# A change to a kernel

A Trainium2 kernel in Tile. Each change is traced through the code before it is run; then its result is given, and at the end why.

## The inputs

From the reference program:

~~~python
D_MODEL = 2048
BATCH = 1
SEQ = 256
DEPTH = 2
N_MIXERS = 2
N_CONV_LAYERS = (DEPTH + 1) // 2
N_GLA_LAYERS = DEPTH // 2
CONV_WIDTH = 31
GLA_HEADS = 4
GLA_DK = D_MODEL // 2
GLA_DV = D_MODEL
GLA_HEAD_K = GLA_DK // GLA_HEADS
GLA_HEAD_V = GLA_DV // GLA_HEADS
GLA_GATE_RANK = 16
GLA_GATE_TAU = 16.0
GLA_CHUNK = 64
GLA_IN_WIDTH = 2 * GLA_DK + 2 * GLA_DV + GLA_GATE_RANK
D_FF = -(-8 * D_MODEL // (3 * 256)) * 256
N_MOD = 6
EPS = 1e-6
kernel_name = "hybrid_conformerconv_gla_sandwich_adaln"
_drawn_inputs = setup_inputs
def setup_inputs(seed: int = 0) -> dict:
    key = jax.random.key(seed)
    ks = iter(jax.random.split(key, 32))
    D = D_MODEL
    def nrm(shape, scale):
        return jax.random.normal(next(ks), shape, jnp.float32) * scale
    def gain(shape):
        return 1.0 + nrm(shape, 0.02)
    return {
        "x": nrm((BATCH, SEQ, D), 1.0),
        "c": nrm((BATCH, D), 1.0),
        "w_ada": nrm((DEPTH, D, N_MOD * D), D ** -0.5),
        "b_ada": nrm((DEPTH, N_MOD * D), 0.02),
        "pre_mix_g": gain((DEPTH, D)),
        "post_mix_g": gain((DEPTH, D)),
        "pre_ffn_g": gain((DEPTH, D)),
        "post_ffn_g": gain((DEPTH, D)),
        "conv_w_pw1": nrm((N_CONV_LAYERS, D, 2 * D), D ** -0.5),
        "conv_b_pw1": nrm((N_CONV_LAYERS, 2 * D), 0.02),
        "conv_w_dw": nrm((N_CONV_LAYERS, CONV_WIDTH, D), CONV_WIDTH ** -0.5),
        "conv_b_dw": nrm((N_CONV_LAYERS, D), 0.02),
        "conv_ln_g": gain((N_CONV_LAYERS, D)),
        "conv_ln_b": nrm((N_CONV_LAYERS, D), 0.02),
        "conv_w_pw2": nrm((N_CONV_LAYERS, D, D), D ** -0.5),
        "conv_b_pw2": nrm((N_CONV_LAYERS, D), 0.02),
        "gla_w_in": nrm((N_GLA_LAYERS, D, GLA_IN_WIDTH), D ** -0.5),
        "gla_w_gate_up": nrm((N_GLA_LAYERS, GLA_GATE_RANK, GLA_DK), GLA_GATE_RANK ** -0.5),
        "gla_b_gate": nrm((N_GLA_LAYERS, GLA_DK), 0.02),
        "gla_norm_g": gain((N_GLA_LAYERS, GLA_DV)),
        "gla_w_out": nrm((N_GLA_LAYERS, GLA_DV, D), GLA_DV ** -0.5),
        "ffn_w_in": nrm((DEPTH, D, 2 * D_FF), D ** -0.5),
        "ffn_w_out": nrm((DEPTH, D_FF, D), D_FF ** -0.5),
    }
def setup_inputs(seed=0):
    import zlib
    import numpy as np
    out = dict(_drawn_inputs(seed))
    spreads = {}
    factors = {'post_mix_g': 3.116,
     'post_ffn_g': 3.977,
     'conv_b_pw1': 4.207,
     'conv_ln_g': 3.003,
     'gla_b_gate': 8.0,
     'gla_norm_g': 179.471,
     'conv_ln_b': 4.084,
     'conv_b_pw2': 2.7}
    for name, (base, spread) in spreads.items():
        noise = np.random.default_rng([zlib.crc32(name.encode()), seed]).standard_normal(out[name].shape)
        drawn = base * np.exp(spread * noise) if base else spread * noise
        out[name] = __import__('jax').numpy.asarray(drawn.astype(out[name].dtype))
    for name, factor in factors.items():
        out[name] = (out[name] * factor).astype(out[name].dtype)
    return out
~~~

## The kernel

This version passes the check below.

~~~python
from contextlib import ExitStack
import concourse.bass as bass
import concourse.tile as tile
from concourse import mybir
from concourse._compat import with_exitstack
F32 = mybir.dt.float32
F32R = mybir.dt.float32r
I8 = mybir.dt.int8
AF = mybir.ActivationFunctionType
ALU = mybir.AluOpType
PSUM = bass.MemoryType.PSUM
P = 128
D = 2048
KD = D // P
T = 256
FF = 5632
KF = FF // P
KH = KF // 2
WIDTH = 31
PAD = WIDTH - 1
HEADS = 4
DK = 1024
KK = DK // P
RANK = 16
EPS = 1e-6
GROUP = 4
TILE = 16
HALF = 8
POOL_TILES = 4
ADA_LATER = -200
SH1, SC1, GT1, SH2, SC2, GT2 = range(6)
PE_CHUNKS = (GT1, SC2, SH2)
PW1_GROUP = 2
def block_order(obs, kt, group):
    head, rest = obs[:group], obs[group:]
    return [(ob, k) for k in range(kt) for ob in head] + [(ob, k) for ob in rest for k in range(kt)]
PW1_OBS = [ob for i in range(KD) for ob in (i, KD + i)]
AQK_OBS = [2 * KK] + [ob for h in range(HEADS) for ob in (2 * h, 2 * h + 1, KK + 2 * h, KK + 2 * h + 1)]
def ffn_in_obs(half):
    return [ob for i in range(half * KH, (half + 1) * KH) for ob in (i, KF + i)]
ORDERS = {
    "pw1": block_order(PW1_OBS, KD, PW1_GROUP),
    "pw2": block_order(list(range(KD)), KD, GROUP),
    "aqk": block_order(AQK_OBS, KD, GROUP),
    "v": [(4 * g + j, k) for g in range(4) for k in range(KD) for j in range(4)],
    "r": block_order(list(range(KD)), KD, 0),
    "wo": block_order(list(range(KD)), KD, 0),
}
for _l in range(2):
    ORDERS[f"in{_l}0"] = block_order(ffn_in_obs(0), KD, GROUP)
    ORDERS[f"in{_l}1"] = block_order(ffn_in_obs(1), KD, 0)
    for _h in range(2):
        ORDERS[f"out{_l}{_h}"] = block_order(list(range(KD)), KH, 0)
def spread(main, extra):
    out, done = [], 0
    for i, m in enumerate(main):
        out.append(m)
        want = (i + 1) * len(extra) // len(main)
        out.extend(extra[done:want])
        done = want
    return out
def tile_order():
    def w(name):
        return [("w", name, i) for i in range(len(ORDERS[name]) // TILE)]
    def ada(layer, *chunks):
        return [("ada", layer, c * KD + i) for c in chunks for i in range(KD)]
    def adap(*chunks):
        return [("adap", PE_CHUNKS.index(c), k) for c in chunks for k in range(KD)]
    pw1, pw2 = w("pw1"), w("pw2")
    late = adap(*PE_CHUNKS)
    order = ada(0, SC1)
    order[2:2] = [("par", 0, 0)]
    order[4:4] = [("x", 0, 0)]
    shift = ada(0, SH1)
    order += shift[:4] + pw1[:1] + shift[4:10] + pw1[1:PW1_GROUP] + shift[10:]
    order += spread(pw1[PW1_GROUP:], late[:26]) + late[26:40]
    order += spread(pw2[:8], late[40:]) + pw2[8:]
    ffn0 = w("in00") + w("out00") + w("in01") + w("out01")
    order += spread(ffn0, ada(0, GT2) + ada(1, SC1, SH1, GT1) + [("masks", 0, 0)])
    order += w("aqk") + w("v")
    order += spread(w("r") + w("wo"), ada(1, SC2, SH2))
    order += spread(w("in10") + w("out10") + w("in11"), ada(1, GT2)) + w("out11")
    return order
COLS = {}
_at = 0
for _name, _n in [
    ("pre_mix_g", 2 * KD), ("post_mix_g", 2 * KD), ("pre_ffn_g", 2 * KD), ("post_ffn_g", 2 * KD),
    ("conv_b_pw1", 2 * KD), ("conv_b_dw", KD), ("conv_ln_g", KD), ("conv_ln_b", KD), ("conv_b_pw2", KD),
    ("gla_norm_g", KD), ("gla_b_gate", KK), ("b_ada", 2 * 6 * KD),
]:
    COLS[_name] = (_at, _n)
    _at += _n
NCOLS = _at
@with_exitstack
def trunk(ctx: ExitStack, tc: tile.TileContext, a: dict, out: bass.AP):
    nc = tc.nc
    const = ctx.enter_context(tc.tile_pool(name="const", bufs=1))
    rawp = ctx.enter_context(tc.tile_pool(name="rawp", bufs=5))
    hip = ctx.enter_context(tc.tile_pool(name="hip", bufs=4))
    lop = ctx.enter_context(tc.tile_pool(name="lop", bufs=4))
    tmp = ctx.enter_context(tc.tile_pool(name="tmp", bufs=2))
    ps = ctx.enter_context(tc.tile_pool(name="ps", bufs=4, space=PSUM))
    ps2 = ctx.enter_context(tc.tile_pool(name="ps2", bufs=1, space=PSUM))
    ones = const.tile([P, P], F32, tag="ones", name="ones")
    nc.vector.memset(ones, 1.0)
    crow = rawp.tile([P, D], F32, tag="raw", name="crow")
    nc.sync.dma_start(out=crow[:1, :], in_=a["c"])
    cc = const.tile([P, KD], F32, tag="cc", name="cc")
    nc.sync.dma_start(out=cc, in_=a["ccol"])
    ident = const.tile([P, P], F32, tag="ident", name="ident")
    x = const.tile([P, KD, T], F32, tag="x", name="x")
    par = const.tile([P, NCOLS], F32, tag="par", name="par")
    masks = const.tile([P, 8, P], I8, tag="masks", name="masks")
    cb = const.tile([P, D], F32, tag="cb", name="cb")
    for j in range(4):
        s = slice(j * 512, (j + 1) * 512)
        pc = ps.tile([P, 512], F32, tag="mm", name=f"cb{j}")
        nc.tensor.matmul(pc, ones[:1, :], crow[:1, s], start=True, stop=True)
        nc.scalar.activation(out=cb[:, s], in_=pc, func=AF.Silu)
    nc.scalar.activation(out=cc, in_=cc, func=AF.Silu)
    def col(name, i):
        return par[:, COLS[name][0] + i : COLS[name][0] + i + 1]
    def cols(name, i, n):
        return par[:, COLS[name][0] + i : COLS[name][0] + i + n]
    inv_d = const.tile([P, 1], F32, tag="inv_d", name="inv_d")
    nc.vector.memset(inv_d, 1.0 / D)
    two_d = const.tile([P, 1], F32, tag="two_d", name="two_d")
    nc.vector.memset(two_d, 2.0 / D)
    inv_e = const.tile([P, 1], F32, tag="inv_e", name="inv_e")
    nc.vector.memset(inv_e, HEADS / D)
    mhalf = const.tile([P, 2], F32, tag="mhalf", name="mhalf")
    nc.vector.memset(mhalf, -0.5)
    mod = const.tile([P, 2 * 6 * KD], F32, tag="mod", name="mod")
    der = const.tile([P, 8, KD], F32, tag="der", name="der")
    h_hi = const.tile([P, KD, T], F32R, tag="h_hi", name="h_hi")
    h_lo = const.tile([P, KD, T], F32R, tag="h_lo", name="h_lo")
    y = const.tile([P, KD, T], F32, tag="y", name="y")
    s_y = const.tile([P, T], F32, tag="s_y", name="s_y")
    s_z = const.tile([P, T], F32, tag="s_z", name="s_z")
    s_xz = const.tile([P, T], F32, tag="s_xz", name="s_xz")
    s_xx = const.tile([P, T], F32, tag="s_xx", name="s_xx")
    order = tile_order()
    ahead = 3
    state = {"next": 0, "emitted": 0, "used": 0}
    halves = {}
    waiting = []
    def modcol(layer, n, k=1):
        at = layer * 6 * KD + n
        return mod[:, at : at + k]
    def chunk_done(layer, chunk):
        m = modcol(layer, chunk * KD, KD)
        kinds = {SC1: (0, "pre_mix_g"), GT1: (1, "post_mix_g"), SC2: (2, "pre_ffn_g"), GT2: (3, "post_ffn_g")}
        if chunk in kinds:
            kind, g = kinds[chunk]
            nc.vector.scalar_tensor_tensor(
                out=der[:, layer * 4 + kind, :], in0=m, scalar=1.0 if kind in (0, 2) else 0.0,
                in1=cols(g, layer * KD, KD), op0=ALU.add, op1=ALU.mult,
            )
    rows = {}
    def ada_rows(raw, n, k):
        if k == 0:
            rows[n] = ps2.tile([P, 512], F32, tag="ss", name=f"ada{n}")
        for j in range(4):
            nc.tensor.matmul(
                rows[n][32 * j : 32 * j + 1, :], cc[:, k : k + 1], raw[:, j * 512 : (j + 1) * 512],
                start=k == 0, stop=k == KD - 1,
            )
        if k < KD - 1:
            return
        got = rows.pop(n)
        flat = rawp.tile([P, TILE * P], F32, tag="raw", name=f"flat{n}")
        for j in range(4):
            r = slice(32 * j, 32 * j + 1)
            if j % 2:
                nc.vector.tensor_copy(flat[:1, j * 512 : (j + 1) * 512], got[r, :])
            else:
                nc.scalar.copy(flat[:1, j * 512 : (j + 1) * 512], got[r, :])
        pc = ps2.tile([P, 512], F32, tag="ss", name=f"adac{n}")
        for b in range(KD):
            nc.tensor.matmul(
                pc[:, b : b + 1], flat[:1, b * P : (b + 1) * P], ones[:1, 0:1],
                start=True, stop=True,
            )
        chunk = PE_CHUNKS[n]
        nc.vector.tensor_tensor(
            out=modcol(0, chunk * KD, KD), in0=pc[:, :KD], in1=cols("b_ada", chunk * KD, KD), op=ALU.add
        )
        chunk_done(0, chunk)
    def run_waiting(upto):
        while waiting and waiting[0][0] <= upto:
            waiting.pop(0)[1]()
    def pump_one():
        kind, name, i = order[state["next"]]
        state["next"] += 1
        if kind == "x":
            nc.sync.dma_start(out=x, in_=a["x"])
            return
        if kind == "par":
            nc.sync.dma_start(out=par, in_=a["par"])
            nc.sync.dma_start(out=ident, in_=a["ident"])
            return
        raw = rawp.tile([P, TILE * P], F32, tag="raw", name=f"raw{state['next']}")
        if kind == "masks":
            mv = raw[:, : 8 * P].rearrange("p (m n) -> p m n", m=8)
            nc.sync.dma_start(out=mv, in_=a["masks"])
            nc.vector.tensor_copy(masks, mv)
            return
        if kind == "adap":
            nc.sync.dma_start(out=raw, in_=a["w_ada_d"][name, i])
            waiting.append((state["emitted"], lambda: ada_rows(raw, name, i)))
            return
        if kind == "ada":
            nc.sync.dma_start(out=raw, in_=a["w_ada"][name, i])
            with tc.high_priority(offset=0 if (name, i // KD) in ((0, SC1), (0, SH1)) else ADA_LATER):
                nc.vector.scalar_tensor_tensor(
                    out=raw, in0=raw, scalar=1.0, in1=cb, op0=ALU.mult, op1=ALU.mult, accum_out=modcol(name, i)
                )
            if i % KD == KD - 1 or (name, i // KD) == (0, SH1):
                first = i if i // KD == SH1 and name == 0 else i - KD + 1
                m = modcol(name, first, i + 1 - first)
                nc.vector.tensor_tensor(
                    out=m, in0=m, in1=cols("b_ada", name * 6 * KD + first, i + 1 - first), op=ALU.add
                )
                if i % KD == KD - 1:
                    chunk_done(name, i // KD)
            if (name, i // KD) == (0, SH1):
                modulate(i % KD, rbx, 0, 0, SH1)
            return
        nc.sync.dma_start(out=raw, in_=a[name][i])
        on_pool = name in ("pw1", "pw2") or (name in ("in00", "in10", "aqk") and i < POOL_TILES)
        eng = nc.gpsimd if on_pool else nc.vector
        for j in range(2):
            part = raw[:, j * HALF * P : (j + 1) * HALF * P]
            hi = hip.tile([P, HALF * P], F32R, tag="hi", name=f"hi{state['emitted']}")
            lo = lop.tile([P, HALF * P], F32R, tag="lo", name=f"lo{state['emitted']}")
            nc.scalar.copy(hi, part)
            eng.tensor_tensor(out=lo, in0=part, in1=hi.bitcast(F32), op=ALU.subtract)
            halves[state["emitted"]] = (hi, lo)
            state["emitted"] += 1
    def pump(upto):
        while state["emitted"] <= upto and state["next"] < len(order):
            if len(waiting) > 2:
                waiting.pop(0)[1]()
            pump_one()
    def next_half():
        i = state["used"]
        state["used"] += 1
        pump(i + ahead)
        run_waiting(i)
        return halves.pop(i)
    def product(name, kts, act, on_done, step=None):
        live = {}
        for idx, (ob, k) in enumerate(ORDERS[name]):
            if idx % HALF == 0:
                w_hi, w_lo = next_half()
            if ob not in live:
                live[ob] = [ps.tile([P, 512], F32, tag="mm", name=f"{name}_{ob}")[:, :T], 0]
            acc, n = live[ob]
            s = slice((idx % HALF) * P, (idx % HALF + 1) * P)
            x_hi, x_lo = act(k)
            nc.tensor.matmul(acc, w_hi[:, s], x_hi, start=n == 0, stop=False)
            nc.tensor.matmul(acc, w_hi[:, s], x_lo, start=False, stop=False)
            nc.tensor.matmul(acc, w_lo[:, s], x_hi, start=False, stop=n == kts - 1)
            live[ob][1] = n + 1
            if n == kts - 1:
                live.pop(ob)
                on_done(ob, acc)
                if step is not None:
                    step()
    def h_act(k):
        return h_hi[:, k, :], h_lo[:, k, :]
    def sum_sq(ssp, sq, w, first, last):
        for t in range(2):
            nc.tensor.matmul(
                ssp[:, t : t + 1], sq[:, t * P : (t + 1) * P], w,
                start=first and t == 0, stop=last, skip_group_check=True,
            )
    def new_ss(name):
        return ps2.tile([P, 512], F32, tag="ss", name=name)[:, :2]
    def power(src, name):
        r = tmp.tile([P, 2], F32, tag="r1", name=f"{name}_r1", bufs=4)
        nc.gpsimd.tensor_tensor(out=r, in0=src, in1=mhalf, op=ALU.pow)
        return r
    def spread_one(r, name):
        dg = tmp.tile([P, 2, P], F32, tag="dg", name=f"{name}_dg", bufs=2)
        nc.vector.tensor_tensor(
            out=dg,
            in0=ident.unsqueeze(1).to_broadcast([P, 2, P]),
            in1=r.unsqueeze(2).to_broadcast([P, 2, P]),
            op=ALU.mult,
        )
        return dg.rearrange("p a b -> p (a b)")
    def spread_tokens(rs, name):
        rb = ps2.tile([P, 512], F32, tag="rb", name=f"{name}_rb")[:, : len(rs) * T]
        for j, r in enumerate(rs):
            nc.tensor.matmul(rb[:, j * T : (j + 1) * T], ones, spread_one(r, f"{name}{j}"), start=True, stop=True)
        return rb
    def rstd(ssp, name):
        r0 = tmp.tile([P, 2], F32, tag="r0", name=f"{name}_r0", bufs=4)
        nc.vector.tensor_scalar(out=r0, in0=ssp, scalar1=EPS, scalar2=None, op0=ALU.add)
        return spread_tokens([power(r0, name)], name)
    def new_sq(name):
        return tmp.tile([P, T], F32, tag="sq", name=name, bufs=3)
    def split(src, hi, lo):
        nc.scalar.copy(hi, src)
        nc.vector.tensor_tensor(out=lo, in0=src, in1=hi.bitcast(F32), op=ALU.subtract)
    def modulate(k, rb, layer, kind, chunk):
        t = tmp.tile([P, T], F32, tag="t", name=f"mt{layer}{kind}{k}", bufs=4)
        sh = modcol(layer, chunk * KD + k)
        nc.vector.scalar_tensor_tensor(
            out=t, in0=x[:, k, :], scalar=der[:, layer * 4 + kind, k : k + 1], in1=rb, op0=ALU.mult, op1=ALU.mult
        )
        nc.scalar.activation(out=h_hi[:, k, :], in_=t, func=AF.Identity, bias=sh)
        nc.vector.scalar_tensor_tensor(
            out=h_lo[:, k, :], in0=t, scalar=sh, in1=h_hi[:, k, :].bitcast(F32), op0=ALU.add, op1=ALU.subtract
        )
    def grow(total, term, first):
        if first:
            nc.vector.tensor_copy(total, term)
        else:
            nc.vector.tensor_tensor(out=total, in0=total, in1=term, op=ALU.add)
    def square_into(total, src, name, first, **kw):
        if first:
            nc.scalar.activation(out=total, in_=src, func=AF.Square, **kw)
            return
        sq = new_sq(name)
        nc.scalar.activation(out=sq, in_=src, func=AF.Square, **kw)
        nc.vector.tensor_tensor(out=total, in0=total, in1=sq, op=ALU.add)
    def gather_x(ob, name):
        square_into(s_xx, x[:, ob, :], f"{name}_x{ob}", ob == 0)
    def gather(ob, name, yo, **kw):
        z = y[:, ob, :]
        aa = der[:, kw.pop("kind"), ob : ob + 1]
        square_into(s_y, yo, f"{name}_y{ob}", ob == 0, **{k: v for k, v in kw.items() if k == "bias"})
        nc.vector.tensor_scalar(
            out=z, in0=yo, scalar1=kw.get("bias", 0.0), scalar2=aa, op0=ALU.add, op1=ALU.mult
        )
        if kw.get("last"):
            return
        if ob == 0:
            nc.vector.tensor_tensor(out=s_xz, in0=z, in1=x[:, ob, :], op=ALU.mult)
        else:
            t = tmp.tile([P, T], F32, tag="t", name=f"{name}_xz{ob}", bufs=4)
            nc.vector.tensor_tensor(out=t, in0=z, in1=x[:, ob, :], op=ALU.mult)
            nc.vector.tensor_tensor(out=s_xz, in0=s_xz, in1=t, op=ALU.add)
        square_into(s_z, z, f"{name}_z{ob}", ob == 0)
    def junction(name, layer, kind, chunk):
        mm = ps2.tile([P, 512], F32, tag="ss", name=f"{name}_m")[:, :8]
        sum_sq(mm[:, :2], s_y, inv_d, True, True)
        sum_sq(mm[:, 2:4], s_xx, inv_d, False, True)
        sum_sq(mm[:, 4:6], s_xz, two_d, False, True)
        sum_sq(mm[:, 6:8], s_z, inv_d, False, True)
        r0 = tmp.tile([P, 2], F32, tag="r0", name=f"{name}_r0", bufs=4)
        nc.vector.tensor_scalar(out=r0, in0=mm[:, :2], scalar1=EPS, scalar2=None, op0=ALU.add)
        ry = power(r0, f"{name}y")
        m = tmp.tile([P, 6], F32, tag="m", name=f"{name}_ms", bufs=1)
        nc.vector.tensor_copy(m, mm[:, 2:8])
        rb = ps2.tile([P, 512], F32, tag="rb", name=f"{name}_rb")
        nc.tensor.matmul(rb[:, :T], ones, spread_one(ry, f"{name}y"), start=True, stop=True)
        e = tmp.tile([P, 2], F32, tag="r0", name=f"{name}_e", bufs=4)
        for t in range(2):
            c = slice(t, t + 1)
            nc.vector.tensor_scalar(
                out=e[:, c], in0=m[:, 4 + t : 5 + t], scalar1=ry[:, c], scalar2=m[:, 2 + t : 3 + t],
                op0=ALU.mult, op1=ALU.add,
            )
        for t in range(2):
            c = slice(t, t + 1)
            nc.vector.tensor_scalar(
                out=e[:, c], in0=e[:, c], scalar1=ry[:, c], scalar2=m[:, c], op0=ALU.mult, op1=ALU.add
            )
        nc.vector.tensor_scalar(out=e, in0=e, scalar1=0.0, scalar2=EPS, op0=ALU.max, op1=ALU.add)
        rx = power(e, f"{name}x")
        def renew(k, n):
            yv, xv = y[:, k : k + n, :], x[:, k : k + n, :]
            nc.vector.tensor_tensor(
                out=yv, in0=yv, in1=rb[:, :T].unsqueeze(1).to_broadcast([P, n, T]), op=ALU.mult
            )
            nc.vector.tensor_tensor(out=xv, in0=xv, in1=yv, op=ALU.add)
        renew(0, 1)
        nc.tensor.matmul(rb[:, T:], ones, spread_one(rx, f"{name}x"), start=True, stop=True)
        pump(state["used"])
        run_waiting(state["used"])
        renew(1, 1)
        for k in range(KD):
            modulate(k, rb[:, T:], layer, kind, chunk)
            if k % 2 == 0 and k + 2 < KD:
                renew(k + 2, 2)
    ssx = None
    pump(-1)
    while order[state["next"]][0] != "w" and order[state["next"]] != ("ada", 0, SH1 * KD):
        pump_one()
    ssx = new_ss("ssx")
    for k in range(KD):
        sq = new_sq(f"x_sq{k}")
        nc.scalar.square(sq, x[:, k, :])
        sum_sq(ssx, sq, inv_d, k == 0, k == KD - 1)
    rbx = rstd(ssx, "nx")
    with tc.tile_pool(name="conv", bufs=1) as cv:
        dw = cv.tile([P, KD, WIDTH], F32, tag="dw", name="dw")
        nc.sync.dma_start(out=dw, in_=a["dw"])
        uc = cv.tile([P, KD, T], F32, tag="uc", name="uc")
        up = [cv.tile([P, PAD + T], F32, tag=f"up{i}", name=f"up{i}") for i in range(4)]
        for u in up:
            nc.vector.memset(u[:, :PAD], 0.0)
        w128 = cv.tile([P, P], F32, tag="w128", name="w128")
        nc.vector.memset(w128, 1.0 / P)
        base = cv.tile([P, T], F32, tag="base", name="base")
        stat = {}
        first = {}
        diag = cv.tile([P, WIDTH, P], F32, tag="diag", name="diag")
        for w in range(WIDTH):
            nc.scalar.activation(out=diag[:, w, :], in_=ident, func=AF.Copy, scale=dw[:, KD - 1, w : w + 1])
        def conv_stats(b):
            if b == 0:
                pb = ps2.tile([P, 512], F32, tag="rb", name="pbase")[:, :T]
                nc.tensor.matmul(pb, w128, uc[:, 0, :], start=True, stop=True)
                nc.scalar.copy(base, pb)
            sq = y[:, b, :]
            if b < KD - 1:
                nc.gpsimd.tensor_tensor(out=uc[:, b, :], in0=uc[:, b, :], in1=base, op=ALU.subtract)
            nc.scalar.square(sq, uc[:, b, :])
        def conv_sums(b):
            if b == 0:
                stat["ps"] = ps2.tile([P, 512], F32, tag="rb", name="lstat")[:, :4]
            sum_sq(stat["ps"][:, :2], uc[:, b, :], inv_d, b == 0, b == KD - 1)
            sum_sq(stat["ps"][:, 2:], y[:, b, :], inv_d, False, b == KD - 1)
        def conv_done(ob, acc):
            b = ob % KD
            if ob < KD:
                xa = cv.tile([P, T], F32, tag="xa", name=f"xa{b}", bufs=2)
                nc.scalar.activation(out=xa, in_=acc, func=AF.Identity, bias=col("conv_b_pw1", b))
                first[b] = xa
                return
            xa = first.pop(b)
            sg = cv.tile([P, T], F32, tag="sg", name=f"sg{b}", bufs=2)
            nc.scalar.activation(out=sg, in_=acc, func=AF.Sigmoid, bias=col("conv_b_pw1", ob))
            u = up[b % 4]
            nc.gpsimd.tensor_tensor(out=u[:, PAD:], in0=xa, in1=sg, op=ALU.mult)
            ca = ps2.tile([P, 512], F32, tag="acc", name=f"ca{b}", bufs=2)[:, :T]
            bias = col("conv_b_dw", b)
            if b == KD - 1:
                for w in range(WIDTH):
                    nc.tensor.matmul(ca, diag[:, w, :], u[:, w : w + T], start=w == 0, stop=w == PAD)
                nc.vector.scalar_tensor_tensor(
                    out=uc[:, b, :], in0=ca, scalar=bias, in1=base, op0=ALU.add, op1=ALU.subtract
                )
                return
            for w in range(WIDTH):
                cw = dw[:, b, w : w + 1]
                if w == 0:
                    nc.scalar.activation(out=ca, in_=u[:, w : w + T], func=AF.Identity, scale=cw, bias=bias)
                else:
                    nc.vector.scalar_tensor_tensor(
                        out=ca, in0=u[:, w : w + T], scalar=cw, in1=ca, op0=ALU.mult, op1=ALU.add
                    )
            nc.scalar.copy(uc[:, b, :], ca)
            conv_stats(b)
        product("pw1", KD, h_act, conv_done)
        for b in range(KD - 2):
            conv_sums(b)
        run_waiting(state["used"])
        while order[state["next"]][0] == "adap":
            pump_one()
            if len(waiting) > 2:
                waiting.pop(0)[1]()
        run_waiting(state["used"])
        conv_sums(KD - 2)
        conv_stats(KD - 1)
        conv_sums(KD - 1)
        m = tmp.tile([P, 4], F32, tag="lm", name="lm", bufs=1)
        nc.vector.tensor_copy(m, stat["ps"])
        v = tmp.tile([P, 2], F32, tag="r0", name="l_v", bufs=4)
        nc.vector.tensor_tensor(out=v, in0=m[:, :2], in1=m[:, :2], op=ALU.mult)
        nc.vector.tensor_tensor(out=v, in0=m[:, 2:], in1=v, op=ALU.subtract)
        nc.vector.tensor_scalar(out=v, in0=v, scalar1=0.0, scalar2=EPS, op0=ALU.max, op1=ALU.add)
        rl = power(v, "nl")
        mr = tmp.tile([P, 2], F32, tag="r0", name="l_mr", bufs=4)
        nc.vector.scalar_tensor_tensor(out=mr, in0=m[:, :2], scalar=-1.0, in1=rl, op0=ALU.mult, op1=ALU.mult)
        both = spread_tokens([rl, mr], "nl")
        for k in range(KD):
            g = col("conv_ln_g", k)
            t = tmp.tile([P, T], F32, tag="t", name=f"lt{k}", bufs=4)
            nc.vector.scalar_tensor_tensor(
                out=t, in0=uc[:, k, :], scalar=g, in1=both[:, :T], op0=ALU.mult, op1=ALU.mult
            )
            nc.vector.scalar_tensor_tensor(out=t, in0=both[:, T:], scalar=g, in1=t, op0=ALU.mult, op1=ALU.add)
            nc.scalar.activation(out=t, in_=t, func=AF.Silu, bias=col("conv_ln_b", k))
            split(t, h_hi[:, k, :], h_lo[:, k, :])
        def pw2_done(ob, acc):
            gather_x(ob, "p")
            gather(ob, "p", acc, kind=1, bias=col("conv_b_pw2", ob))
        product("pw2", KD, h_act, pw2_done)
    def ffn(layer):
        with tc.tile_pool(name=f"ffn{layer}", bufs=1) as fp:
            m_hi = fp.tile([P, KH, T], F32R, tag="m_hi", name=f"m_hi{layer}")
            m_lo = fp.tile([P, KH, T], F32R, tag="m_lo", name=f"m_lo{layer}")
            for half in range(2):
                gates = {}
                def in_done(ob, acc):
                    if ob < KF:
                        g = tmp.tile([P, T], F32, tag="t", name=f"g{layer}{ob}", bufs=4)
                        nc.scalar.activation(out=g, in_=acc, func=AF.Silu)
                        gates[ob] = g
                        return
                    i = ob - KF
                    g = gates.pop(i)
                    nc.vector.tensor_tensor(out=g, in0=acc, in1=g, op=ALU.mult)
                    split(g, m_hi[:, i - half * KH, :], m_lo[:, i - half * KH, :])
                product(f"in{layer}{half}", KD, h_act, in_done)
                def out_done(ob, acc):
                    yo = y[:, ob, :]
                    if half == 0:
                        nc.scalar.copy(yo, acc)
                        if layer == 0:
                            gather_x(ob, f"f{layer}")
                        return
                    nc.vector.tensor_tensor(out=yo, in0=acc, in1=yo, op=ALU.add)
                    gather(ob, f"f{layer}", yo, kind=4 * layer + 3, last=layer == 1)
                product(f"out{layer}{half}", KH, lambda k: (m_hi[:, k, :], m_lo[:, k, :]), out_done)
    junction("j0", 0, 2, SH2)
    ffn(0)
    junction("j1", 1, 0, SH1)
    with tc.tile_pool(name="gla", bufs=1) as gp:
        sc0 = gp.tile([P, HEADS, T], F32, tag="sc0", name="sc0")
        sc1 = gp.tile([P, HEADS, P], F32, tag="sc1", name="sc1")
        nc.vector.memset(sc0, 0.0)
        nc.vector.memset(sc1, 0.0)
        vt = y.rearrange("p (t k) n -> p t (k n)", t=2)
        with tc.tile_pool(name="scores", bufs=1) as sp:
            wgu = sp.tile([RANK, DK], F32, tag="wgu", name="wgu")
            nc.sync.dma_start(out=wgu, in_=a["wgu"])
            at = sp.tile([P, T], F32, tag="at", name="at")
            bc = sp.tile([P, KK, T], F32, tag="bc", name="bc")
            gm = y[:, :KK, :]
            keep = sp.tile([P, T], F32, tag="keep", name="keep")
            nc.vector.memset(keep, 1.0)
            work = []
            def gates():
                nc.scalar.preload_act_table_set("natural_log_exp_and_others")
                for j in range(KK):
                    z = ps2.tile([P, 512], F32, tag="acc", name=f"z{j}", bufs=2)[:, :T]
                    nc.tensor.matmul(z, wgu[:, j * P : (j + 1) * P], at[:RANK, :], start=True, stop=True)
                    bg = col("gla_b_gate", j)
                    nc.scalar.activation(out=bc[:, j, :], in_=z, func=AF.Abs, bias=bg)
                    nc.vector.tensor_scalar(
                        out=gm[:, j, :], in0=z, scalar1=bg, scalar2=0.0, op0=ALU.add, op1=ALU.min
                    )
                nc.scalar.activation(out=bc, in_=bc, func=AF.Exp, scale=-1.0)
                nc.scalar.activation(out=bc, in_=bc, func=AF.Ln, bias=1.0)
                nc.vector.tensor_tensor(out=gm, in0=gm, in1=bc, op=ALU.subtract)
                for j in range(KK):
                    nc.vector.tensor_tensor_scan(
                        out=bc[:, j, :], data0=keep, data1=gm[:, j, :], initial=0.0, op0=ALU.mult, op1=ALU.add
                    )
            qk = {}
            def level(h, s):
                q, k = qk[h]
                n = 2 * T // (2 * s)
                src = bc[:, 2 * h : 2 * h + 2, :].rearrange("p k (m s) -> p (k m) s", s=2 * s)
                e = sp.tile([P, 2, T], F32, tag="e", name=f"e{h}_{s}", bufs=3)
                ev = e.rearrange("p k (m s) -> p (k m) s", s=2 * s)
                nc.vector.tensor_tensor(
                    out=ev, in0=src, in1=src[:, :, s - 1 : s].to_broadcast([P, n, 2 * s]), op=ALU.subtract
                )
                for w, sgn, m in ((slice(0, s), -1.0, k), (slice(s, 2 * s), 1.0, q)):
                    nc.scalar.activation(out=ev[:, :, w], in_=ev[:, :, w], func=AF.Exp, scale=sgn / 16.0)
                    mv = m.rearrange("p k (m s) -> p (k m) s", s=2 * s)
                    nc.vector.tensor_tensor(out=ev[:, :, w], in0=ev[:, :, w], in1=mv[:, :, w], op=ALU.mult)
                sps = ps2.tile([P, 512], F32, tag="acc", name=f"s{h}_{s}", bufs=2)
                if s == P:
                    for j in range(2):
                        nc.tensor.matmul(sps[:, :P], e[:, j, :P], e[:, j, P:], start=j == 0, stop=j == 1)
                    nc.scalar.copy(sc0[:, h, P:], sps[:, :P])
                    return
                merge(h, sps, e, e, {64: 0, 32: 1, 16: 2, 8: 3, 4: 4, 2: 5, 1: 6}[s])
            def merge(h, sps, lhs, rhs, m):
                for t in range(2):
                    c = slice(t * P, (t + 1) * P)
                    for j in range(2):
                        nc.tensor.matmul(sps[:, c], lhs[:, j, c], rhs[:, j, c], start=j == 0, stop=j == 1)
                nc.vector.copy_predicated(sc0[:, h, :P], masks[:, m, :], sps[:, :P])
                nc.vector.copy_predicated(sc1[:, h, :], masks[:, m, :], sps[:, P:T])
            def diagonal(h):
                q, k = qk[h]
                sps = ps2.tile([P, 512], F32, tag="acc", name=f"s{h}_0", bufs=2)
                merge(h, sps, k, q, 7)
            def aqk_done(ob, acc):
                if ob == 2 * KK:
                    nc.scalar.copy(at[:RANK, :], acc[:RANK, :])
                    gates()
                    return
                h = (ob % KK) // 2
                if h not in qk:
                    qk[h] = [
                        sp.tile([P, 2, T], F32, tag=tag, name=f"{tag}{h}", bufs=HEADS) for tag in ("q", "k")
                    ]
                which = ob // KK
                nc.scalar.activation(
                    out=qk[h][which][:, ob % 2, :], in_=acc, func=AF.Copy, scale=1.0 if which else 0.0625
                )
                if which and ob % 2:
                    work.extend((h, s) for s in (128, 64, 32, 16, 8, 4, 2, 1, 0))
            def step(n=1):
                for _ in range(n):
                    if work:
                        h, s = work.pop(0)
                        if s:
                            level(h, s)
                        else:
                            diagonal(h)
            product("aqk", KD, h_act, aqk_done, step)
            accs = {}
            for idx, (ob, k) in enumerate(ORDERS["v"]):
                if idx % HALF == 0:
                    w_hi, w_lo = next_half()
                if ob % 4:
                    continue
                g = ob // 4
                if k == 0:
                    accs = [ps.tile([P, 512], F32, tag="mm", name=f"v{g}_{t}") for t in range(2)]
                s = slice((idx % HALF) * P, (idx % HALF + 4) * P)
                for t in range(2):
                    c = slice(t * P, (t + 1) * P)
                    nc.tensor.matmul(accs[t], h_hi[:, k, c], w_hi[:, s], start=k == 0, stop=False)
                    nc.tensor.matmul(accs[t], h_hi[:, k, c], w_lo[:, s], start=False, stop=False)
                    nc.tensor.matmul(accs[t], h_lo[:, k, c], w_hi[:, s], start=False, stop=k == KD - 1)
                if k == KD - 1:
                    for t in range(2):
                        nc.scalar.copy(vt[:, t, g * 512 : (g + 1) * 512], accs[t])
                if k % 2:
                    step()
            step(len(work))
        with tc.tile_pool(name="og", bufs=1) as op:
            o_hi = op.tile([P, KD, T], F32R, tag="o_hi", name="o_hi")
            o_lo = op.tile([P, KD, T], F32R, tag="o_lo", name="o_lo")
            on = {}
            def attend(h):
                ssp = new_ss(f"sso{h}")
                o = [op.tile([P, T], F32, tag="o", name=f"o{h}{j}", bufs=6) for j in range(4)]
                for j in range(4):
                    e = slice((4 * h + j) * P, (4 * h + j + 1) * P)
                    po = ps2.tile([P, 512], F32, tag="acc", name=f"po{h}{j}", bufs=2)[:, :T]
                    nc.tensor.matmul(po, vt[:, 0, e], sc0[:, h, :], start=True, stop=False)
                    nc.tensor.matmul(po[:, P:], vt[:, 1, e], sc1[:, h, :], start=False, stop=True)
                    sq = new_sq(f"o_sq{h}{j}")
                    nc.scalar.square(sq, po)
                    nc.vector.tensor_copy(o[j], po)
                    sum_sq(ssp, sq, inv_e, j == 0, j == 3)
                rbo = rstd(ssp, f"no{h}")
                for j in range(4):
                    nc.vector.scalar_tensor_tensor(
                        out=o[j], in0=o[j], scalar=col("gla_norm_g", 4 * h + j), in1=rbo,
                        op0=ALU.mult, op1=ALU.mult,
                    )
                on[h] = o
            def r_done(ob, acc):
                sr = tmp.tile([P, T], F32, tag="t", name=f"sr{ob}", bufs=4)
                nc.scalar.activation(out=sr, in_=acc, func=AF.Silu)
                nc.vector.tensor_tensor(out=sr, in0=sr, in1=on[ob // 4][ob % 4], op=ALU.mult)
                gather_x(ob, "w")
                split(sr, o_hi[:, ob, :], o_lo[:, ob, :])
                if ob % 4 == 1 and ob // 4 + 1 < HEADS:
                    attend(ob // 4 + 1)
            attend(0)
            product("r", KD, h_act, r_done)
            def wo_done(ob, acc):
                gather(ob, "w", acc, kind=5)
            product("wo", KD, lambda k: (o_hi[:, k, :], o_lo[:, k, :]), wo_done)
    junction("j2", 1, 2, SH2)
    ffn(1)
    ss = new_ss("ss_end")
    sum_sq(ss, s_y, inv_d, True, True)
    rb = rstd(ss, "end")
    rs = tmp.tile([P, T], F32, tag="t", name="end_rs", bufs=4)
    nc.scalar.copy(rs, rb)
    for eng, by, blocks in ((nc.vector, rb, range(0, 10)), (nc.gpsimd, rs, range(10, KD))):
        for k in blocks:
            eng.tensor_tensor(out=y[:, k, :], in0=y[:, k, :], in1=by, op=ALU.mult)
            eng.tensor_tensor(out=x[:, k, :], in0=x[:, k, :], in1=y[:, k, :], op=ALU.add)
            if k % 2:
                nc.sync.dma_start(out=out[:, k - 1 : k + 1, :], in_=x[:, k - 1 : k + 1, :])
def kernel(**inputs):
    import numpy as np
    import concourse.bacc as bacc
    from concourse.bass_utils import run_bass_kernel_spmd
    f = {k: np.asarray(v) for k, v in inputs.items()}
    def tiles(w, name):
        seq = np.array(ORDERS[name])
        k, n = w.shape
        blocks = w.reshape(k // P, P, n // P, P)[seq[:, 1], :, seq[:, 0], :]
        t = blocks.reshape(len(seq) // TILE, TILE, P, P).transpose(0, 2, 1, 3)
        return np.ascontiguousarray(t).reshape(len(seq) // TILE, P, TILE * P)
    def columns(v):
        return v.reshape(-1, P).T
    arr = {}
    arr["x"] = np.ascontiguousarray(f["x"][0].T.reshape(KD, P, T).transpose(1, 0, 2))
    arr["c"] = f["c"].reshape(1, D)
    arr["ccol"] = np.ascontiguousarray(f["c"].reshape(KD, P).T)
    arr["w_ada_d"] = np.stack([f["w_ada"][0][:, c * D : (c + 1) * D].reshape(KD, P, D) for c in PE_CHUNKS])
    arr["w_ada"] = np.ascontiguousarray(f["w_ada"].transpose(0, 2, 1)).reshape(2, 6 * KD, P, D)
    par = np.empty((P, NCOLS), f["x"].dtype)
    for name, (at, n) in COLS.items():
        par[:, at : at + n] = columns(f[name])
    arr["par"] = par
    arr["dw"] = np.ascontiguousarray(f["conv_w_dw"][0].reshape(WIDTH, KD, P).transpose(2, 1, 0))
    i, j = np.meshgrid(np.arange(P), np.arange(P))
    m = np.zeros((P, 8, P), np.float32)
    for n, s in enumerate((64, 32, 16, 8, 4, 2, 1)):
        m[:, n, :] = (i > j) & ((i // (2 * s)) == (j // (2 * s))) & ((i // s) != (j // s))
    m[:, 7, :] = i == j
    arr["masks"] = m
    arr["ident"] = np.eye(P, dtype=np.float32)
    arr["pw1"] = tiles(f["conv_w_pw1"][0], "pw1")
    arr["pw2"] = tiles(f["conv_w_pw2"][0], "pw2")
    w_in = f["gla_w_in"][0]
    aqk = np.zeros((D, 2 * DK + P), w_in.dtype)
    aqk[:, : 2 * DK] = w_in[:, : 2 * DK]
    aqk[:, 2 * DK : 2 * DK + RANK] = w_in[:, 2 * DK + 2 * D :]
    arr["aqk"] = tiles(aqk, "aqk")
    arr["v"] = tiles(w_in[:, 2 * DK : 2 * DK + D], "v")
    arr["r"] = tiles(w_in[:, 2 * DK + D : 2 * DK + 2 * D], "r")
    arr["wo"] = tiles(f["gla_w_out"][0], "wo")
    arr["wgu"] = np.ascontiguousarray(f["gla_w_gate_up"][0])
    for l in range(2):
        for h in range(2):
            arr[f"in{l}{h}"] = tiles(f["ffn_w_in"][l], f"in{l}{h}")
            arr[f"out{l}{h}"] = tiles(f["ffn_w_out"][l][h * KH * P : (h + 1) * KH * P], f"out{l}{h}")
    nc = bacc.Bacc("TRN2", target_bir_lowering=False, num_devices=1)
    arrays, aps = {}, {}
    for name, v in arr.items():
        arrays[f"in_{name}_dram"] = v
        aps[name] = nc.dram_tensor(f"in_{name}_dram", v.shape, mybir.dt.from_np(v.dtype), kind="ExternalInput").ap()
    out = nc.dram_tensor("out_0_dram", (P, KD, T), F32, kind="ExternalOutput").ap()
    with tile.TileContext(nc, schedule_with_timeline_sim=True) as tc:
        trunk(tc, aps, out)
    res = run_bass_kernel_spmd(nc, [arrays], core_ids=[0])
    got = np.asarray(res.results[0]["out_0_dram"])
    return np.ascontiguousarray(got.transpose(2, 1, 0).reshape(1, T, D))
~~~

## The check

Each version is built for the chip and then run in the instruction-level simulator with its race detector on. The run must end, and the outputs must be finite and agree with the reference within bounds. A version can fail by a data race, a semaphore race, a deadlock, NaN or inf, wrong values, a read of memory that it has not written, or a refusal by the build. The simulator fills memory that was never written with NaN and refuses most reads of bytes that still belong to an earlier tile. Tile gives a tile its slot at its first write; tiles of one tag take their slots in the order in which the code first writes them, while other ready work may be reordered; a deadlock over slots is found when the kernel is built. The race detector takes semaphore waits and drains, with what follows from them, as order. Queue order serves between TensorE's matmuls and transposes, except in the row-tile case below; on another engine it does not order a compute instruction's write after an earlier compute instruction's read, whatever the distance. It also counts as data races, when nothing orders them, two engines on one PSUM bank and 32-partition quadrant, reads included; two matmuls from different row tiles of one tiling mode into one bank and quadrant; and two Pool instructions in which different Q7 cores both read or both write the same 16 partitions, the cores being counted from each operand's start partition. A wait on an engine's compute instruction covers its earlier compute instructions. Most reads of SBUF or PSUM bytes last written under another tensor's name are refused, padding included.

## Change 1, to the kernel above

~~~diff
--- before.py
+++ after.py
@@ -28,6 +28,8 @@
 HALF = 8
 POOL_TILES = 4
 ADA_LATER = -200
+CRITICAL = 3000
+PE_TAPS = 12
 SH1, SC1, GT1, SH2, SC2, GT2 = range(6)
 PE_CHUNKS = (GT1, SC2, SH2)
 PW1_GROUP = 2
@@ -276,7 +278,7 @@
                 start=first and t == 0, stop=last, skip_group_check=True,
             )
     def new_ss(name):
-        return ps2.tile([P, 512], F32, tag="ss", name=name)[:, :2]
+        return ps2.tile([P, 512], F32, tag="ss", name=name)
     def power(src, name):
         r = tmp.tile([P, 2], F32, tag="r1", name=f"{name}_r1", bufs=4)
         nc.gpsimd.tensor_tensor(out=r, in0=src, in1=mhalf, op=ALU.pow)
@@ -390,7 +392,7 @@
     pump(-1)
     while order[state["next"]][0] != "w" and order[state["next"]] != ("ada", 0, SH1 * KD):
         pump_one()
-    ssx = new_ss("ssx")
+    ssx = new_ss("ssx")[:, :2]
     for k in range(KD):
         sq = new_sq(f"x_sq{k}")
         nc.scalar.square(sq, x[:, k, :])
@@ -408,8 +410,15 @@
         base = cv.tile([P, T], F32, tag="base", name="base")
         stat = {}
         first = {}
-        diag = cv.tile([P, WIDTH, P], F32, tag="diag", name="diag")
-        for w in range(WIDTH):
+        later = []
+        mean_w = cv.tile([P, 32], F32, tag="mean_w", name="mean_w")
+        nc.vector.memset(mean_w, 1.0 / D)
+        pick = cv.tile([P, 2], F32, tag="pick", name="pick")
+        nc.vector.memset(pick, 0.0)
+        for q in range(4):
+            nc.vector.memset(pick[32 * q : 32 * q + 32, q % 2 : q % 2 + 1], 1.0 / 32)
+        diag = cv.tile([P, PE_TAPS, P], F32, tag="diag", name="diag")
+        for w in range(PE_TAPS):
             nc.scalar.activation(out=diag[:, w, :], in_=ident, func=AF.Copy, scale=dw[:, KD - 1, w : w + 1])
         def conv_stats(b):
             if b == 0:
@@ -422,9 +431,12 @@
             nc.scalar.square(sq, uc[:, b, :])
         def conv_sums(b):
             if b == 0:
-                stat["ps"] = ps2.tile([P, 512], F32, tag="rb", name="lstat")[:, :4]
-            sum_sq(stat["ps"][:, :2], uc[:, b, :], inv_d, b == 0, b == KD - 1)
-            sum_sq(stat["ps"][:, 2:], y[:, b, :], inv_d, False, b == KD - 1)
+                stat["ps"] = ps2.tile([P, 512], F32, tag="rb", name="lstat")[:, :T]
+            for j, src in enumerate((uc, y)):
+                q = 32 * (2 * (b % 2) + j)
+                nc.tensor.matmul(
+                    stat["ps"][q : q + 32, :], mean_w, src[:, b, :], start=b < 2, stop=b >= KD - 2
+                )
         def conv_done(ob, acc):
             b = ob % KD
             if ob < KD:
@@ -440,11 +452,24 @@
             ca = ps2.tile([P, 512], F32, tag="acc", name=f"ca{b}", bufs=2)[:, :T]
             bias = col("conv_b_dw", b)
             if b == KD - 1:
-                for w in range(WIDTH):
-                    nc.tensor.matmul(ca, diag[:, w, :], u[:, w : w + T], start=w == 0, stop=w == PAD)
-                nc.vector.scalar_tensor_tensor(
-                    out=uc[:, b, :], in0=ca, scalar=bias, in1=base, op0=ALU.add, op1=ALU.subtract
-                )
+                with tc.high_priority(offset=CRITICAL):
+                    for w in range(PE_TAPS):
+                        nc.tensor.matmul(ca, diag[:, w, :], u[:, w : w + T], start=w == 0, stop=w == PE_TAPS - 1)
+                    parts = [ps.tile([P, 512], F32, tag="mm", name=f"cb{i}")[:, :T] for i in range(2)]
+                    for w in range(PE_TAPS, WIDTH):
+                        o, cw = parts[w % 2], dw[:, b, w : w + 1]
+                        if w < PE_TAPS + 2:
+                            nc.scalar.activation(
+                                out=o, in_=u[:, w : w + T], func=AF.Identity, scale=cw,
+                                bias=bias if w == PE_TAPS else 0.0,
+                            )
+                        else:
+                            nc.vector.scalar_tensor_tensor(
+                                out=o, in0=u[:, w : w + T], scalar=cw, in1=o, op0=ALU.mult, op1=ALU.add
+                            )
+                    nc.vector.tensor_tensor(out=uc[:, b, :], in0=parts[0], in1=base, op=ALU.subtract)
+                    nc.vector.tensor_tensor(out=uc[:, b, :], in0=parts[1], in1=uc[:, b, :], op=ALU.add)
+                    nc.vector.tensor_tensor(out=uc[:, b, :], in0=ca, in1=uc[:, b, :], op=ALU.add)
                 return
             for w in range(WIDTH):
                 cw = dw[:, b, w : w + 1]
@@ -456,27 +481,36 @@
                     )
             nc.scalar.copy(uc[:, b, :], ca)
             conv_stats(b)
+            later.append(b)
+            if len(later) > 2:
+                conv_sums(later.pop(0))
         product("pw1", KD, h_act, conv_done)
-        for b in range(KD - 2):
-            conv_sums(b)
         run_waiting(state["used"])
         while order[state["next"]][0] == "adap":
             pump_one()
             if len(waiting) > 2:
                 waiting.pop(0)[1]()
         run_waiting(state["used"])
-        conv_sums(KD - 2)
-        conv_stats(KD - 1)
-        conv_sums(KD - 1)
-        m = tmp.tile([P, 4], F32, tag="lm", name="lm", bufs=1)
-        nc.vector.tensor_copy(m, stat["ps"])
+        with tc.high_priority(offset=CRITICAL):
+            conv_stats(KD - 1)
+            for b in later + [KD - 1]:
+                conv_sums(b)
+            flat = new_sq("l_flat")
+            nc.vector.tensor_copy(flat, stat["ps"])
+            pm = new_ss("l_pm")[:, :4]
+            for t in range(2):
+                nc.tensor.matmul(
+                    pm[:, 2 * t : 2 * t + 2], flat[:, t * P : (t + 1) * P], pick, start=True, stop=True
+                )
+        m = tmp.tile([P, 2, 2], F32, tag="lm", name="lm", bufs=1)
+        nc.vector.tensor_copy(m, pm.rearrange("p (t q) -> p q t", t=2))
         v = tmp.tile([P, 2], F32, tag="r0", name="l_v", bufs=4)
-        nc.vector.tensor_tensor(out=v, in0=m[:, :2], in1=m[:, :2], op=ALU.mult)
-        nc.vector.tensor_tensor(out=v, in0=m[:, 2:], in1=v, op=ALU.subtract)
+        nc.vector.tensor_tensor(out=v, in0=m[:, 0, :], in1=m[:, 0, :], op=ALU.mult)
+        nc.vector.tensor_tensor(out=v, in0=m[:, 1, :], in1=v, op=ALU.subtract)
         nc.vector.tensor_scalar(out=v, in0=v, scalar1=0.0, scalar2=EPS, op0=ALU.max, op1=ALU.add)
         rl = power(v, "nl")
         mr = tmp.tile([P, 2], F32, tag="r0", name="l_mr", bufs=4)
-        nc.vector.scalar_tensor_tensor(out=mr, in0=m[:, :2], scalar=-1.0, in1=rl, op0=ALU.mult, op1=ALU.mult)
+        nc.vector.scalar_tensor_tensor(out=mr, in0=m[:, 0, :], scalar=-1.0, in1=rl, op0=ALU.mult, op1=ALU.mult)
         both = spread_tokens([rl, mr], "nl")
         for k in range(KD):
             g = col("conv_ln_g", k)
@@ -636,7 +670,7 @@
             o_lo = op.tile([P, KD, T], F32R, tag="o_lo", name="o_lo")
             on = {}
             def attend(h):
-                ssp = new_ss(f"sso{h}")
+                ssp = new_ss(f"sso{h}")[:, :2]
                 o = [op.tile([P, T], F32, tag="o", name=f"o{h}{j}", bufs=6) for j in range(4)]
                 for j in range(4):
                     e = slice((4 * h + j) * P, (4 * h + j + 1) * P)
@@ -669,7 +703,7 @@
             product("wo", KD, lambda k: (o_hi[:, k, :], o_lo[:, k, :]), wo_done)
     junction("j2", 1, 2, SH2)
     ffn(1)
-    ss = new_ss("ss_end")
+    ss = new_ss("ss_end")[:, :2]
     sum_sq(ss, s_y, inv_d, True, True)
     rb = rstd(ss, "end")
     rs = tmp.tile([P, T], F32, tag="t", name="end_rs", bufs=4)
~~~

### Trace

1. The hunks, in order.
- Constants `CRITICAL = 3000` and `PE_TAPS = 12` are added.
- `new_ss` returns the whole 512-column tile of PSUM tag "ss". Its callers `ssx`, `ssp` and `ss` slice `[:, :2]` themselves.
- `later`, `mean_w` [128,32] and `pick` [128,2] are added. `diag` shrinks from 31 to 12 taps.
- `conv_sums` writes four 32-partition quadrants of `lstat` (tag "rb"), 256 columns each.
- Block 15 of the convolution is split into 12 PE taps into `ca` and 19 taps into two "mm" tiles, under high priority.
- `conv_sums` is called inside `conv_done`, two blocks late. The loop after `product` is gone.
- The tail copies `lstat` to `flat` (tag "sq") and reduces it through `l_pm`, a new tile of tag "ss". `m` becomes [128,2,2].

2. `new_ss` slices. `ssx`, `sso{h}` and `ss_end` still see two columns, and `l_pm` takes four. Nothing changes in the bytes used by the old callers.

3. `mean_w`, `pick`, `diag`. `mean_w` is filled whole with 1/2048. `pick` is zeroed, then quadrants 0 and 2 get 1/32 in column 0, and quadrants 1 and 3 get 1/32 in column 1. `diag` taps 0..11 are written before block 15 reads taps 0..11. SBUF shrinks by 19·512 bytes per partition, against under 200 added.

4. `conv_sums` quadrants. b=0 writes partitions 0–31 (`uc`) and 32–63 (`y`). b=1 writes 64–95 and 96–127. b=14 goes to the first pair again and b=15 to the second. `start=b < 2` sets the flag once per quadrant, and `stop` falls at 14 and 15. Does one start clear another quadrant's sums? The Trainium skill's PSUM page says the zero region on trn2 is the bank times the quadrants written, so each clear stays in its own quadrant. All four use K=128, so no two row tiles meet. Closed.

5. Calls. `later` reaches three at b=2, so sums of 0 are issued; at b=14 sums of 12 are issued. Left over: [13, 14], then 15. Every block is summed once, in order. `lstat` takes the single "rb" slot after `pbase`, whose only reader is the copy to `base` at b=0. The next "rb" tile is `nl_rb`, after `flat` is read. The slot passes along in code order.

6. Block 15. `parts[0]` starts at w=12 with the bias, `parts[1]` at w=13 with 0.0. w=14..30 alternate on the right tiles. Each VectorE instruction has one PSUM tensor input: `in1=o`, then `parts[0]`, `parts[1]`, `ca` in turn. The result is all taps plus bias minus `base`, as before. `conv_stats(15)` skips the subtraction and squares into `y[:, 15, :]`. Two "mm" tiles of four are held, and the previous accumulators of "pw1" are all finished or need only ScalarE. No cycle there.

7. Arithmetic of the tail. `pm[token, 2t+q]` is the sum over 32 equal rows, times 1/32, of both quadrants of kind q. The view "p (t q) -> p q t" puts means in `m[:, 0, :]` and mean squares in `m[:, 1, :]`. The second `start=True` clears bits, not the data of columns 0–1. Values are right, if the instructions run.

8. The "ss" slot of `l_pm`. Tag "ss" is in `ps2`, with `bufs=1`. Other users around here are `ada{n}` (16 adap tiles long) and `adac{n}`. Which adap tiles have been issued at this point? `late` has 48 entries: n=0 is 0..15, n=1 is 16..31, n=2 is 32..47. `tile_order` puts `late[:26]` among pw1, then `late[26:40]`, and `late[40:]` between the first eight pw2 tiles. So n=2 straddles the end of the convolution.

9. Counting the pump. pw1 has 512 blocks: 32 tiles, 64 halves. At i=61, `pump(64)` with `emitted` 64 pumps the remaining adap tiles through `late[39]` and pw2[0] (`emitted` 66). At i=63, `pump(66)` pumps `late[40]` and pw2[1] (`emitted` 68). After `product`, `used` is 64. `run_waiting(64)` runs every entry tagged 64, which includes `late[32..39]`, that is n=2, k=0..7. The `while` then pumps `late[41]` and stops at pw2[2]. Entries for `late[40]` (66) and `late[41]` (68) stay waiting, since `len(waiting)` is 2.

10. So when `l_pm` is first written in the code, `rows[2]` (`ada2`) has been started and has had k=0..7. Its accesses k=8..15 and the copies to `flat2` come later, inside `product("pw2", ...)`. `ada2` was first written earlier, so it owns the only slot; its release depends on all its accessors. `l_pm` must wait for them.

11. Could the scheduler move those later accesses ahead of `l_pm`? They need only `cc` and their raw tiles, so PE may take them early. The raw tiles come in the order pw2[0], l40, pw2[1], l41, pw2[2], l42, ..., pw2[7], l47, in tag "raw" with `bufs=5`. A pw2 raw tile is released only after its split into `hi` and `lo`, each with four slots. pw2[0] and pw2[1] fill all four. Those are freed only by pw2 matmuls, which read `h_hi` and `h_lo`.

12. `h_hi` for pw2 comes from the LayerNorm loop, which reads `both`, hence `rl`, `m`, `pm`: it follows `l_pm`. With that blocked, pw2[2] onward keep their raw slots. l42 to l45 can pass through free slots, but after pw2[2], [3], [4], [5], [6] all five slots are held. l46 comes next and never gets one, so k=14 and k=15 of `ada2` never run.

13. The cycle: `l_pm` waits for `ada2`; `ada2` waits for the l46 raw tile; that waits for a pw2 raw tile; that waits for a `hi` slot; that waits for a pw2 matmul; that waits for `h_hi`, which waits for `l_pm`. `CRITICAL` priority changes no edge in it. The old statistics read `lstat` in "rb" directly and took no "ss" tile there, so this wait is new.

14. Weighing. The quadrant sums, tap split and final values hold up by steps 4 to 7. The slot cycle of step 13 holds whatever the order of ready work, and a cycle over slots is found when the kernel is built. The forecast is a deadlock at build, over the single "ss" slot.

Verdict before the run: it deadlocks (chance of passing: 4 in 100).

### Result

The version deadlocked.

~~~text
DeadlockException: Deadlock detected!
Tile l_pm_3293 (needed by I-3294, InstMatmult from kernel.py::502) is waiting for a slot of tag 'ss' of pool 'ps2' (bufs=1); all of that tag's slots are held by ada2_3102.
Tile hi68_3439 (needed by I-3441, InstTensorCopy from kernel.py::238) is waiting for a slot of tag 'hi' of pool 'hip' (bufs=4); all of that tag's slots are held by hi64_3139, hi65_3143, hi66_3206, hi67_3210.
Tile raw120_3814 (needed by I-3815, InstDMACopy from kernel.py::211) is waiting for a slot of tag 'raw' of pool 'rawp' (bufs=5); all of that tag's slots are held by raw111_3437, raw113_3501, raw115_3565, raw117_3629, raw119_3738.
If the tiles on a line above must be live at the same time, raise bufs= for their tag or give some of them another tag.
  line 769, in kernel: with tile.TileContext(nc, schedule_with_timeline_sim=True) as tc:
~~~

## Trying a fix

Step 13 found this cycle: `l_pm_3293` wants the one "ss" slot that `ada2_3102` holds, while `hi68_3439` and `raw120_3814` are its `hi` and raw links. The repair gives `l_pm` a bank outside "ss"; "acc" has its two slots and no later tenant before `z0`.

~~~diff
--- before.py
+++ after.py
@@ -498,5 +498,5 @@
             flat = new_sq("l_flat")
             nc.vector.tensor_copy(flat, stat["ps"])
-            pm = new_ss("l_pm")[:, :4]
+            pm = ps2.tile([P, 512], F32, tag="acc", name="l_pm", bufs=2)[:, :4]
             for t in range(2):
                 nc.tensor.matmul(
~~~

`l_pm` now follows `ca14` and `ca15` in "acc". It needs only a slot of "acc", and the last readers of `ca14` and `ca15` are earlier in the code, so the LayerNorm no longer waits for `ada2`. PSUM stays at eight banks: four "mm", one "ss", one "rb", two "acc". The left risk is a fault in the quadrant sums or the strided view that the deadlock hid; steps 4 to 7 speak against it. Chance of passing: 88 in 100.

The patched version passed the check.

The run confirms that moving `l_pm` to "acc" removes the deadlock and that the quadrant sums, split taps and strided view give passing values together. No run tested those hunks singly, and the patched version was not run on a chip. The patch cures the fault and gives up nothing of the change, since `flat` already follows `ca14` and `ca15`. By the counts of the code, placing `late[40:]` ahead of the pw2 tiles in `tile_order` would also finish `ada2` before `l_pm` is first written; no run tried it.

## Why change 1 failed

The deciding rule is stated under The check: a tile gets its slot at its first write, and tiles of one tag are first written in code order. "ss" of `ps2` has `bufs=1`, so a new tile waits for all accesses of the open one. The earlier kernel has the same straddling `ada2`, but its statistics were read straight from `lstat` under "rb" and took no "ss" tile there.

On a chip. The build stops while the instructions are being ordered, so no program exists and nothing reaches a chip.

The trace in hindsight. The forecast of the trace was right. Step 13 decided it, resting on the counts of steps 9 to 12.

Step 9 is false in one place: `run_waiting(64)` "includes `late[32..39]`". The `len(waiting) > 2` test in `pump` had already popped up to `late[38]`, the last while pumping pw2[1] at i=63, so only `late[39]` was left there. The state after it, k=0..7 done, is still right.

The result settles step 11's question whether early issue could free `ada2`; it could not. The pass of the patched version, with `l_pm` under "acc", supports steps 4 to 7 on values and ordering.

To carry over. When a change takes a new tile from a tag, find whether tiles still open at that point in code order can hold all `bufs` slots of the tag, and whether their remaining accesses wait, through data or through slots of other tags, for work that needs the new tile.
